# Tail of the MoE block: the TensorE schedule that adds the last expert pair's rows into PSUM ahead of the turned token rows

A Trainium2 kernel in raw Bass, reviewed for correctness before it was run.

## The reference

~~~python
import math, functools
import jax, jax.numpy as jnp
from jax import lax
import numpy as np
D_MODEL = 1024
BATCH = 1
SEQ = 512
DEPTH = 1
DEC_BATCH = 8
DEC_SEQ = 4
PAST_LEN = 1024
PAGE_SIZE = 128
EPS = 1e-6
SSD_HEAD_DIM = 64
SSD_INNER = D_MODEL
SSD_HEADS = SSD_INNER // SSD_HEAD_DIM
SSD_GROUPS = 4
SSD_HPG = SSD_HEADS // SSD_GROUPS
SSD_STATE = 128
SSD_CONV = 4
SSD_CHUNK = 128
SSD_CONV_DIM = SSD_INNER + 2 * SSD_GROUPS * SSD_STATE
ATT_HEADS = 8
ATT_HEAD_DIM = 128
ATT_KV_HEADS = 2
ATT_GROUP = ATT_HEADS // ATT_KV_HEADS
IDX_HEADS = 8
IDX_DIM = 64
TOPK_MAX = 256
Q_BLOCK = 128
N_BUCKETS = 32
MAX_DISTANCE = 128
SC_WIDTH = D_MODEL
SC_KERNEL = 3
N_EXPERT_GROUPS = 4
EXPERTS_PER_GROUP = 8
N_EXPERTS = N_EXPERT_GROUPS * EXPERTS_PER_GROUP
EXPERT_FF = 256
TOP_K_EXPERTS = 2
IN_SIZES = (SSD_INNER, SSD_CONV_DIM, SSD_HEADS,
            ATT_HEADS * ATT_HEAD_DIM, ATT_KV_HEADS * ATT_HEAD_DIM, ATT_KV_HEADS * ATT_HEAD_DIM,
            IDX_HEADS * IDX_DIM, IDX_DIM, IDX_HEADS,
            SC_WIDTH, SC_WIDTH, SC_WIDTH,
            3 * D_MODEL)
N_IN = sum(IN_SIZES)
kernel_name = "hybrid_ssd_dsa_shortconv_hmoe_step"
F32 = jnp.float32
def rms_norm(x, w):
    xf = x.astype(F32)
    y = xf * lax.rsqrt(jnp.mean(xf * xf, axis=-1, keepdims=True) + EPS)
    return (y * w.astype(F32)).astype(x.dtype)
def ada_modulation(c, w, b):
    m = jax.nn.silu(c) @ w + b
    return jnp.split(m[:, None, :], 6, axis=-1)
def causal_dwconv(u, prev, w):
    k = w.shape[0]
    n = u.shape[1]
    full = jnp.concatenate([prev.astype(u.dtype), u], axis=1)
    out = sum(full[:, i:i + n] * w[i] for i in range(k))
    return out, full[:, full.shape[1] - (k - 1):]
def t5_bucket(dist):
    n = jnp.maximum(dist, 0)
    max_exact = N_BUCKETS // 2
    large = max_exact + (jnp.log(jnp.maximum(n, 1).astype(F32) / max_exact)
                         / math.log(MAX_DISTANCE / max_exact) * (N_BUCKETS - max_exact)).astype(jnp.int32)
    large = jnp.minimum(large, N_BUCKETS - 1)
    return jnp.where(n < max_exact, n, large)
def ssd_scan(x, dt, a, bm, cm, h0, chunk):
    b, l, g, j, p = x.shape
    n = bm.shape[-1]
    c = l // chunk
    dt = dt.astype(F32)
    adt = (dt * a).reshape(b, c, chunk, g, j)
    xdt = (x.astype(F32) * dt[..., None]).reshape(b, c, chunk, g, j, p)
    bm = bm.astype(F32).reshape(b, c, chunk, g, n)
    cm = cm.astype(F32).reshape(b, c, chunk, g, n)
    cs = jnp.cumsum(adt, axis=2)
    causal = jnp.tril(jnp.ones((chunk, chunk), dtype=bool))
    seg = cs[:, :, :, None] - cs[:, :, None, :]
    decay_ls = jnp.exp(jnp.where(causal[None, None, :, :, None, None], seg, -jnp.inf))
    cb = jnp.einsum('bclgn,bcsgn->bclsg', cm, bm)
    y_diag = jnp.einsum('bclsgj,bcsgjp->bclgjp', cb[..., None] * decay_ls, xdt)
    decay_to_end = jnp.exp(cs[:, :, -1:] - cs)
    chunk_states = jnp.einsum('bcsgn,bcsgj,bcsgjp->bcgjpn', bm, decay_to_end, xdt)
    chunk_decay = jnp.exp(cs[:, :, -1])
    def step(h, inp):
        st, dec = inp
        return h * dec[..., None, None] + st, h
    h_final, h_in = lax.scan(step, h0.astype(F32),
                             (jnp.moveaxis(chunk_states, 1, 0), jnp.moveaxis(chunk_decay, 1, 0)))
    h_in = jnp.moveaxis(h_in, 0, 1)
    y_off = jnp.einsum('bclgn,bcgjpn,bclgj->bclgjp', cm, h_in, jnp.exp(cs))
    return (y_diag + y_off).reshape(b, l, g, j, p), h_final
def ssd_mixer(z, xbc, dt_raw, conv_prev, h0, conv_w, conv_b, dt_bias, a_log, d_skip, norm_w):
    b, l, _ = z.shape
    xbc, conv_new = causal_dwconv(xbc, conv_prev, conv_w)
    xbc = jax.nn.silu(xbc + conv_b)
    xs, bm, cm = jnp.split(xbc, [SSD_INNER, SSD_INNER + SSD_GROUPS * SSD_STATE], axis=-1)
    dt = jax.nn.softplus(dt_raw.astype(F32) + dt_bias.astype(F32))
    a = -jnp.exp(a_log.astype(F32))
    chunk = SSD_CHUNK if l % SSD_CHUNK == 0 else l
    xs5 = xs.reshape(b, l, SSD_GROUPS, SSD_HPG, SSD_HEAD_DIM)
    y, h_final = ssd_scan(xs5, dt.reshape(b, l, SSD_GROUPS, SSD_HPG), a.reshape(SSD_GROUPS, SSD_HPG),
                          bm.reshape(b, l, SSD_GROUPS, SSD_STATE), cm.reshape(b, l, SSD_GROUPS, SSD_STATE),
                          h0.reshape(b, SSD_GROUPS, SSD_HPG, SSD_HEAD_DIM, SSD_STATE), chunk)
    y = y + d_skip.astype(F32).reshape(SSD_GROUPS, SSD_HPG, 1) * xs5.astype(F32)
    gy = (y.reshape(b, l, SSD_INNER) * jax.nn.silu(z.astype(F32))).reshape(b, l, SSD_GROUPS, -1)
    gy = gy * lax.rsqrt(jnp.mean(gy * gy, axis=-1, keepdims=True) + EPS)
    out = (gy.reshape(b, l, SSD_INNER) * norm_w.astype(F32)).astype(z.dtype)
    return out, conv_new, h_final.reshape(b, SSD_HEADS, SSD_HEAD_DIM, SSD_STATE).astype(z.dtype)
def indexer_topk(qi, wi, ki, q_pos, k_pos, topk):
    s = jax.nn.relu(jnp.einsum('bqhd,bld->bqlh', qi, ki).astype(F32) * IDX_DIM ** -0.5)
    score = jnp.einsum('bqlh,bqh->bql', s, wi.astype(F32)) * IDX_HEADS ** -0.5
    score = jnp.where(k_pos[None, None, :] <= q_pos[None, :, None], score, -jnp.inf)
    _, idx = lax.top_k(score, topk)
    return idx
def attend_selected(q, k_sel, v_sel, key_pos, q_pos, rel_bias):
    b, nq = q.shape[:2]
    nsel = k_sel.shape[2]
    qg = q.reshape(b, nq, ATT_KV_HEADS, ATT_GROUP, ATT_HEAD_DIM)
    logits = jnp.einsum('bqhgd,bqnhd->bqhgn', qg, k_sel).astype(F32) * ATT_HEAD_DIM ** -0.5
    dist = q_pos[None, :, None] - key_pos
    bias = rel_bias[t5_bucket(dist)].astype(F32)
    bias = bias.reshape(b, nq, nsel, ATT_KV_HEADS, ATT_GROUP).transpose(0, 1, 3, 4, 2)
    valid = (dist >= 0)[:, :, None, None, :]
    p = jax.nn.softmax(jnp.where(valid, logits + bias, -jnp.inf), axis=-1).astype(v_sel.dtype)
    out = jnp.einsum('bqhgn,bqnhd->bqhgd', p, v_sel)
    return out.reshape(b, nq, ATT_HEADS * ATT_HEAD_DIM)
def dsa_prompt(q, k, v, qi, ki, wi, rel_bias):
    b, s = q.shape[:2]
    topk = min(TOPK_MAX, s // 4)
    nb = s // Q_BLOCK
    k_pos = jnp.arange(s, dtype=jnp.int32)
    take = jax.vmap(lambda arr, ix: arr[ix])
    def blk(args):
        i, qb, qib, wib = args
        q_pos = i * Q_BLOCK + jnp.arange(Q_BLOCK, dtype=jnp.int32)
        idx = indexer_topk(qib, wib, ki, q_pos, k_pos, topk)
        return attend_selected(qb, take(k, idx), take(v, idx), idx, q_pos, rel_bias)
    to_blocks = lambda a: a.reshape(b, nb, Q_BLOCK, *a.shape[2:]).swapaxes(0, 1)
    out = lax.map(blk, (jnp.arange(nb, dtype=jnp.int32), to_blocks(q), to_blocks(qi), to_blocks(wi)))
    return out.swapaxes(0, 1).reshape(b, s, ATT_HEADS * ATT_HEAD_DIM)
def dsa_sample(q, k, v, qi, ki, wi, cache_k, cache_v, cache_kidx, page_table, rel_bias):
    b, n_new = q.shape[:2]
    past = page_table.shape[1] * PAGE_SIZE
    total = past + n_new
    topk = min(TOPK_MAX, total // 4)
    q_pos = past + jnp.arange(n_new, dtype=jnp.int32)
    k_pos = jnp.arange(total, dtype=jnp.int32)
    ki_past = cache_kidx[page_table].reshape(b, past, IDX_DIM).astype(ki.dtype)
    idx = indexer_topk(qi, wi, jnp.concatenate([ki_past, ki], axis=1), q_pos, k_pos, topk)
    in_past = (idx < past)[..., None, None]
    pidx = jnp.minimum(idx, past - 1)
    phys = jax.vmap(lambda pt, ix: pt[ix])(page_table, pidx // PAGE_SIZE)
    off = pidx % PAGE_SIZE
    nidx = jnp.clip(idx - past, 0, n_new - 1)
    take = jax.vmap(lambda arr, ix: arr[ix])
    k_sel = jnp.where(in_past, cache_k[phys, off].astype(k.dtype), take(k, nidx))
    v_sel = jnp.where(in_past, cache_v[phys, off].astype(v.dtype), take(v, nidx))
    return attend_selected(q, k_sel, v_sel, idx, q_pos, rel_bias)
def hier_moe(h, wg, we, w_gate, w_up, w_down):
    b, l, _ = h.shape
    pg = jax.nn.softmax((h @ wg).astype(F32), axis=-1)
    g_sel = jnp.argmax(pg, axis=-1)
    pg_sel = jnp.max(pg, axis=-1)
    fine = (h @ we).astype(F32).reshape(b, l, N_EXPERT_GROUPS, EXPERTS_PER_GROUP)
    gidx = jnp.broadcast_to(g_sel[..., None, None], (b, l, 1, EXPERTS_PER_GROUP))
    pf = jax.nn.softmax(jnp.take_along_axis(fine, gidx, axis=2)[:, :, 0], axis=-1)
    top_p, top_i = lax.top_k(pf, TOP_K_EXPERTS)
    wts = pg_sel[..., None] * top_p / jnp.sum(top_p, axis=-1, keepdims=True)
    expert_id = g_sel[..., None] * EXPERTS_PER_GROUP + top_i
    combine = jnp.sum(jax.nn.one_hot(expert_id, N_EXPERTS, dtype=F32) * wts[..., None], axis=-2).astype(h.dtype)
    gate = jnp.einsum('bld,edf->blef', h, w_gate)
    up = jnp.einsum('bld,edf->blef', h, w_up)
    act = jax.nn.silu(gate) * up * combine[..., None]
    return jnp.einsum('blef,efd->bld', act, w_down)
def parallel_mixer(h, lw, attend, ssm_conv_prev, ssm_h0, sc_conv_prev):
    b, l, _ = h.shape
    split_at = np.cumsum(IN_SIZES)[:-1].tolist()
    (z, xbc, dt_raw, q, k, v, qi, ki, wi, gb, gc, hv, gate_logits) = jnp.split(h @ lw['w_in'], split_at, axis=-1)
    y_a, ssm_conv_new, ssm_h = ssd_mixer(z, xbc, dt_raw, ssm_conv_prev, ssm_h0, lw['ssm_conv_w'], lw['ssm_conv_b'],
                                         lw['ssm_dt_bias'], lw['ssm_a_log'], lw['ssm_d'], lw['ssm_norm_w'])
    k = k.reshape(b, l, ATT_KV_HEADS, ATT_HEAD_DIM)
    v = v.reshape(b, l, ATT_KV_HEADS, ATT_HEAD_DIM)
    y_b = attend(q.reshape(b, l, ATT_HEADS, ATT_HEAD_DIM), k, v, qi.reshape(b, l, IDX_HEADS, IDX_DIM), ki, wi)
    u, sc_conv_new = causal_dwconv(gc * hv, sc_conv_prev, lw['sc_conv_w'])
    y_c = gb * u
    g_a, g_b, g_c = jnp.split(jax.nn.sigmoid(gate_logits), 3, axis=-1)
    merged = g_a * (y_a @ lw['w_out_ssm']) + g_b * (y_b @ lw['w_out_att']) + g_c * (y_c @ lw['w_out_sc'])
    return merged @ lw['w_o'], (k, v, ki, ssm_h, ssm_conv_new, sc_conv_new)
def layer_forward(x, c, lw, attend, ssm_conv_prev, ssm_h0, sc_conv_prev):
    shift1, scale1, gate1, shift2, scale2, gate2 = ada_modulation(c, lw['ada_w'], lw['ada_b'])
    h = rms_norm(x, lw['norm1_w']) * (1 + scale1) + shift1
    mix, new_state = parallel_mixer(h, lw, attend, ssm_conv_prev, ssm_h0, sc_conv_prev)
    x = x + gate1 * mix
    h = rms_norm(x, lw['norm2_w']) * (1 + scale2) + shift2
    x = x + gate2 * hier_moe(h, lw['router_group_w'], lw['router_expert_w'], lw['exp_w_gate'], lw['exp_w_up'], lw['exp_w_down'])
    return x, new_state
def setup_inputs(seed: int = 0) -> dict:
    key = jax.random.key(seed)
    ks = iter(jax.random.split(key, 40))
    nrm = lambda shape, scale: jax.random.normal(next(ks), shape, F32) * scale
    n_pages = PAST_LEN // PAGE_SIZE
    n_pool = (DEC_BATCH * n_pages * 5) // 4
    page_table = jax.random.permutation(next(ks), n_pool)[:DEC_BATCH * n_pages].reshape(DEC_BATCH, n_pages).astype(jnp.int32)
    dt0 = jnp.exp(jax.random.uniform(next(ks), (DEPTH, SSD_HEADS)) * (math.log(0.1) - math.log(1e-3)) + math.log(1e-3))
    return {
        'x_prompt': nrm((BATCH, SEQ, D_MODEL), 1.0),
        'x_sample': nrm((DEC_BATCH, DEC_SEQ, D_MODEL), 1.0),
        'c_prompt': nrm((BATCH, D_MODEL), 1.0),
        'c_sample': nrm((DEC_BATCH, D_MODEL), 1.0),
        'cache_k': nrm((DEPTH, n_pool, PAGE_SIZE, ATT_KV_HEADS, ATT_HEAD_DIM), 1.0),
        'cache_v': nrm((DEPTH, n_pool, PAGE_SIZE, ATT_KV_HEADS, ATT_HEAD_DIM), 1.0),
        'cache_kidx': nrm((DEPTH, n_pool, PAGE_SIZE, IDX_DIM), 1.0),
        'state_ssm': nrm((DEPTH, DEC_BATCH, SSD_HEADS, SSD_HEAD_DIM, SSD_STATE), 0.3),
        'state_ssm_conv': nrm((DEPTH, DEC_BATCH, SSD_CONV - 1, SSD_CONV_DIM), 1.0),
        'state_sc_conv': nrm((DEPTH, DEC_BATCH, SC_KERNEL - 1, SC_WIDTH), 1.0),
        'page_table': page_table,
        'ada_w': nrm((DEPTH, D_MODEL, 6 * D_MODEL), 0.5 * D_MODEL ** -0.5),
        'ada_b': nrm((DEPTH, 6 * D_MODEL), 0.01),
        'norm1_w': 1.0 + nrm((DEPTH, D_MODEL), 0.01),
        'norm2_w': 1.0 + nrm((DEPTH, D_MODEL), 0.01),
        'w_in': nrm((DEPTH, D_MODEL, N_IN), D_MODEL ** -0.5),
        'ssm_conv_w': nrm((DEPTH, SSD_CONV, SSD_CONV_DIM), SSD_CONV ** -0.5),
        'ssm_conv_b': nrm((DEPTH, SSD_CONV_DIM), 0.01),
        'ssm_dt_bias': dt0 + jnp.log(-jnp.expm1(-dt0)),
        'ssm_a_log': jnp.log(jax.random.uniform(next(ks), (DEPTH, SSD_HEADS), minval=1.0, maxval=16.0)),
        'ssm_d': 1.0 + nrm((DEPTH, SSD_HEADS), 0.1),
        'ssm_norm_w': 1.0 + nrm((DEPTH, SSD_INNER), 0.01),
        'sc_conv_w': nrm((DEPTH, SC_KERNEL, SC_WIDTH), SC_KERNEL ** -0.5),
        'rel_bias': nrm((N_BUCKETS, ATT_HEADS), 0.5),
        'w_out_ssm': nrm((DEPTH, SSD_INNER, D_MODEL), SSD_INNER ** -0.5),
        'w_out_att': nrm((DEPTH, ATT_HEADS * ATT_HEAD_DIM, D_MODEL), (ATT_HEADS * ATT_HEAD_DIM) ** -0.5),
        'w_out_sc': nrm((DEPTH, SC_WIDTH, D_MODEL), SC_WIDTH ** -0.5),
        'w_o': nrm((DEPTH, D_MODEL, D_MODEL), D_MODEL ** -0.5),
        'router_group_w': nrm((DEPTH, D_MODEL, N_EXPERT_GROUPS), D_MODEL ** -0.5),
        'router_expert_w': nrm((DEPTH, D_MODEL, N_EXPERTS), D_MODEL ** -0.5),
        'exp_w_gate': nrm((DEPTH, N_EXPERTS, D_MODEL, EXPERT_FF), D_MODEL ** -0.5),
        'exp_w_up': nrm((DEPTH, N_EXPERTS, D_MODEL, EXPERT_FF), D_MODEL ** -0.5),
        'exp_w_down': nrm((DEPTH, N_EXPERTS, EXPERT_FF, D_MODEL), EXPERT_FF ** -0.5),
        'final_norm_w': 1.0 + nrm((D_MODEL,), 0.01),
    }
def reference(x_prompt, x_sample, c_prompt, c_sample, cache_k, cache_v, cache_kidx, state_ssm, state_ssm_conv,
              state_sc_conv, page_table, ada_w, ada_b, norm1_w, norm2_w, w_in, ssm_conv_w, ssm_conv_b, ssm_dt_bias,
              ssm_a_log, ssm_d, ssm_norm_w, sc_conv_w, rel_bias, w_out_ssm, w_out_att, w_out_sc, w_o,
              router_group_w, router_expert_w, exp_w_gate, exp_w_up, exp_w_down, final_norm_w):
    xp, xs = x_prompt, x_sample
    bp = xp.shape[0]
    prompt_rows = [[] for _ in range(6)]
    sample_rows = [[] for _ in range(6)]
    prompt_attn = functools.partial(dsa_prompt, rel_bias=rel_bias)
    for l in range(DEPTH):
        lw = {'ada_w': ada_w[l], 'ada_b': ada_b[l], 'norm1_w': norm1_w[l], 'norm2_w': norm2_w[l], 'w_in': w_in[l],
              'ssm_conv_w': ssm_conv_w[l], 'ssm_conv_b': ssm_conv_b[l], 'ssm_dt_bias': ssm_dt_bias[l],
              'ssm_a_log': ssm_a_log[l], 'ssm_d': ssm_d[l], 'ssm_norm_w': ssm_norm_w[l], 'sc_conv_w': sc_conv_w[l],
              'w_out_ssm': w_out_ssm[l], 'w_out_att': w_out_att[l], 'w_out_sc': w_out_sc[l], 'w_o': w_o[l],
              'router_group_w': router_group_w[l], 'router_expert_w': router_expert_w[l],
              'exp_w_gate': exp_w_gate[l], 'exp_w_up': exp_w_up[l], 'exp_w_down': exp_w_down[l]}
        xp, st_p = layer_forward(
            xp, c_prompt, lw, prompt_attn,
            jnp.zeros((bp, SSD_CONV - 1, SSD_CONV_DIM), xp.dtype),
            jnp.zeros((bp, SSD_HEADS, SSD_HEAD_DIM, SSD_STATE), xp.dtype),
            jnp.zeros((bp, SC_KERNEL - 1, SC_WIDTH), xp.dtype))
        sample_attn = functools.partial(dsa_sample, cache_k=cache_k[l], cache_v=cache_v[l], cache_kidx=cache_kidx[l],
                                        page_table=page_table, rel_bias=rel_bias)
        xs, st_s = layer_forward(xs, c_sample, lw, sample_attn, state_ssm_conv[l], state_ssm[l], state_sc_conv[l])
        for i in range(6):
            prompt_rows[i].append(st_p[i])
            sample_rows[i].append(st_s[i])
    y_prompt = rms_norm(xp, final_norm_w)
    y_sample = rms_norm(xs, final_norm_w)
    k_p, v_p, kidx_p, ssm_p, ssm_conv_p, sc_conv_p = [jnp.stack(r) for r in prompt_rows]
    k_s, v_s, kidx_s, ssm_s, ssm_conv_s, sc_conv_s = [jnp.stack(r) for r in sample_rows]
    return (y_prompt, y_sample, k_p, v_p, kidx_p, ssm_p, ssm_conv_p, sc_conv_p,
            k_s, v_s, kidx_s, ssm_s, ssm_conv_s, sc_conv_s)
_drawn_inputs = setup_inputs
def setup_inputs(seed=0):
    import zlib
    import numpy as np
    out = dict(_drawn_inputs(seed))
    spreads = {}
    factors = {'cache_k': 8.15,
     'cache_kidx': 3.376,
     'norm1_w': 4.181,
     'norm2_w': 7.771,
     'ssm_conv_b': 11.56,
     'ssm_d': 5.34,
     'ssm_norm_w': 21.919,
     'rel_bias': 3.667,
     'final_norm_w': 175.109}
    for name, (base, spread) in spreads.items():
        noise = np.random.default_rng([zlib.crc32(name.encode()), seed]).standard_normal(out[name].shape)
        drawn = base * np.exp(spread * noise) if base else spread * noise
        out[name] = __import__('jax').numpy.asarray(drawn.astype(out[name].dtype))
    for name, factor in factors.items():
        out[name] = (out[name] * factor).astype(out[name].dtype)
    return out
~~~

## The kernel before

This version passed the check below.

Parts that the change does not touch are left out, as marked.

~~~python
from collections import defaultdict
from contextlib import ExitStack
import numpy as np
import concourse.bass as bass
from concourse import mybir
F32 = mybir.dt.float32
I32 = mybir.dt.int32
U32 = mybir.dt.uint32
ACT = mybir.ActivationFunctionType
ALU = mybir.AluOpType
AX = mybir.AxisListType.X
P = 128
D = 1024
DC = D // P
SEQ = 512
QT = SEQ // P
NB, NS = 8, 4
NEW = NB * NS
NT = SEQ + NEW
HALF = NT // 2
NSEQ = 1 + NB
PAGE = 128
PAGES = 8
PAST = PAGE * PAGES
POOL = 80
KEYS = PAST + NEW
H_ATT, DH, KV = 8, 128, 2
GRP = H_ATT // KV
H_IDX, D_IDX = 8, 64
TOPK_P, TOPK_S = min(256, SEQ // 4), min(256, (PAST + NS) // 4)
H_SSD, P_SSD, N_SSD, G_SSD = 16, 64, 128, 4
HPG = H_SSD // G_SSD
XBC = 16
K_SSD, K_SC = 4, 3
SEG_P, SEG_S = K_SSD - 1 + SEQ, K_SSD - 1 + NS
W_XB = SEG_P + NB * SEG_S
SSEG_P, SSEG_S = K_SC - 1 + SEQ, K_SC - 1 + NS
W_SC = SSEG_P + NB * SSEG_S
NE, FF = 32, 256
NG, EPG = 4, 8
NP = NE // 2
CAP = 64
ROUNDS = -(-(SEQ + NB * NS) // CAP)
NO_ROW = 4 * NT
EPS = 1e-6
NEG_ADD = -1e30
NOT_KEY = -1e38
CHOSEN = -3e38
REL = 384
REL_TOP = 255
RING = 8
T_ADA = 0
T_KI = 16
T_QI = T_KI + 1
T_K = T_QI + 4
T_V = T_K + 2
T_Q = T_V + 2
T_Z = T_Q + 8
T_SHORT = T_Z + 48 + 32
T_MERGE = T_SHORT + 16
T_O = T_MERGE + 32
T_END = T_O + 8
# ... lines 63 to 66 left out
O_Z, O_XBC, O_DT, O_Q, O_K, O_V, O_QI, O_KI, O_WI, O_GB, O_GC, O_HV, O_GATE = (
# ... lines 68 to 106 left out
CONST_AT = {}
# ... lines 108 to 111 left out
CONST_W = _at
PARAM_AT = {}
# ... lines 114 to 120 left out
PARAM_W = _at
# ... lines 122 to 140 left out
def build(nc, ins, outs):
    ctx = ExitStack()
    with ctx:
        in_use = []
        def sem(name):
            in_use.append(nc.alloc_semaphore(name=name))
# ... lines 147 to 155 left out
        A = Arena(ctx.enter_context(nc.sbuf_tensor("arena", [P, size], F32)), size)
# ... lines 157 to 201 left out
        psum = ctx.enter_context(nc.psum_tensor("psum", [P, 8, 512], F32))
        pair = [psum[:, 2 * i:2 * i + 2, 0:HALF] for i in range(4)]
        QUARTERS = tuple((NEW * j, NEW) for j in range(4))
        QUARTER = NT // 4
# ... lines 206 to 221 left out
        rel_dram = nc.dram_tensor("rel_dram", [H_ATT, P, REL + 1], F32).ap()
        short_dram = nc.dram_tensor("short_dram", [8, P, NT], F32).ap()
# ... lines 224 to 319 left out
        cs_dram = nc.dram_tensor("cs_dram", [P, P], F32).ap()
        y_rows = nc.dram_tensor("y_rows", [2 * NT, D], F32).ap()
# ... lines 322 to 345 left out
        TWO = [(T_QI, qiT[:, 0:2, :]), (T_QI + 2, qiT[:, 2:4, :]), (T_K, kT)] + [
# ... lines 347 to 353 left out
        page_tab = ctx.enter_context(nc.sbuf_tensor("page_tab", [1, NB * PAGES], I32))
# ... lines 355 to 360 left out
        IDX_UNITS = [(qt, h) for qt in range(1, QT) for h in range(H_IDX)]
        IDX_AT = [6 * (j // 2) + 4 * (j % 2) for j in range(9)]
        s_kiout = sem("index_keys_out")
        s_smps, s_smout, s_kidup = sem("small_turned"), sem("small_out"), sem("index_keys_twice")
        KC = [(0, 512), (512, 512), (1024, NEW)]
        ROWS_BANK, TURN_BANK = (6, 7, 4, 5), (6, 6, 7, 4)
        with nc.Block() as block:
# ... lines 368 to 708 left out
            LX = W_XB - 3
            LS = W_SC - 2
# ... lines 711 to 726 left out
            FIRST_OUTS = outs_written[0]
# ... lines 728 to 731 left out
            A_UNITS = [(qt, h) for qt in range(QT) for h in range(H_ATT)]
            NU = len(A_UNITS)
            N_MAIN = 48
            A0 = 6
            N_SEVEN = 24
            XB_FIRST = 12
            Z_FIRST = 20
            XB_ROWS = [*range(4, 16), *range(4)]
# ... lines 740 to 748 left out
            CONVS = {34: 1, 36: 1, 38: 1, 39: 1, 40: 1, 41: 2, 42: 1, 43: 2, 44: 1, 45: 2, 46: 1, 47: 2}
# ... lines 750 to 1056 left out
            def _(dve):
# ... lines 1058 to 1174 left out
                PROMPT_ROUNDS = (3, 3, 2, 2, 2, 2, 2)
                NEW_ROUNDS = (3, 2, 2, 3, 2, 2, 3, 3, 3, 3, 2, 2, 2)
                N_NEW = len(PROMPT_ROUNDS) + len(NEW_ROUNDS)
# ... lines 1178 to 1224 left out
            LAST_OUTS = outs_written[0]
# ... lines 1226 to 1479 left out
        EARLY = 6
        early_x, early_b = A.at(a_x, 8, NT), A.at(a_xb + 12 * W_XB, 2 * EARLY - 8, NT)
        early = [early_x[:, i, :] for i in range(8)] + [early_b[:, i, :] for i in range(2 * EARLY - 8)]
        N_HALF = 4 * EARLY
# ... lines 1484 to 1493 left out
        C_UNITS = [(i, g) for i in range(QT) for g in range(G_SSD)]
        NCU = len(C_UNITS)
# ... lines 1496 to 1514 left out
        MADE_XDT, MADE_ARGS, MADE_DECAYED, MADE_MIX, MADE_Y = range(1, 6)
        NEW_TURNED, NEW_DECAYS, NEW_CARRIED, NEW_CB, NEW_OFF, NEW_Y = range(1, 7)
# ... lines 1517 to 1524 left out
        SPREAD = NB * (NEW + NS)
# ... lines 1526 to 1549 left out
        LATE = 8 - EARLY
        N_SEVEN = 8
        SWAPPED = (1, 0)
        T_SEVEN = T_MERGE + 16
# ... lines 1554 to 1583 left out
        with nc.Block() as block:
# ... lines 1585 to 2208 left out
            XG = 4
# ... lines 2210 to 2212 left out
            BLOCKS, SLOTS, LEAD = 3 * NP, 8, 4
# ... lines 2214 to 2220 left out
            W_BLK = 4 * D
# ... lines 2222 to 2260 left out
            NR = 5
            W_LG = NE + 8
# ... lines 2263 to 2297 left out
            h2_rows = nc.dram_tensor("h2_rows", [NT, D], F32).ap()
# ... lines 2299 to 2715 left out
                    for p in range(NP):
                        if p == NP - 1:
                            down(r, p - 1)
                        gate_up(r, p)
                        if p + 1 < NP:
                            turn_x(r, p + 1)
                        if 0 < p < NP - 1:
                            down(r, p - 1)
                        turn_act(r, p)
                        if p == 4:
                            pe.wait_ge(s_oh, r * 4 + 2)
                            turn_slots(r, range(4))
                        if p == 5:
                            pe.wait_ge(s_oh, r * 4 + 3)
                            turn_slots(r, (4,))
                        if p == 9:
                            pe.wait_ge(s_oh, r * 4 + 4)
                            slots(r + 2, 0)
                            slots(r + 2, 1)
                    down(r, NP - 1)
                    pe.wait_ge(s_yo, r * NP + (NP + 1))
            @block.scalar
            def _(act):
                with act.Fori(0, rounds(act)) as r:
                    for p in range(NP):
                        k = p % 2
                        act.wait_ge(s_gu, r * NP + (p + 1 + LEAD))
                        act.activation(sil[:, k, :], psum[:, 2 + k, 0:FF], ACT.Silu).then_inc(s_silu12, 1)
                        act.wait_ge(s_aps, r * NP + (p + 1))
                        act.activation(actT[:, k, :], psum[:, 6, 0:2 * P], ACT.Copy).then_inc(s_asb, 1)
            @block.vector
            def _(dve):
                def mix(r, p):
                    k = p % 2
                    dve.wait_ge(s_silu12, r * NP + (p + 1))
                    dve.tensor_tensor(actb[:, k, :], sil[:, k, :], psum[:, 2 + k, FF:2 * FF],
                                      ALU.mult).then_inc(s_act, 1)
                def y_out(r, p):
                    k = p % 2
                    dve.wait_ge(s_dn, r * NP + (p + 1 + LEAD))
                    if k:
                        dve.wait_ge(scat[1], r * (8 * NP) + (p // 2 + 1) * 16)
                    elif p:
                        dve.wait_ge(scat[0], r * (8 * NP) + p // 2 * 16)
                    if p == 1:
                        dve.tensor_copy(tab_last, tab_i[:, NP - 1:NP])
                    dve.tensor_scalar(yst[:, k, :].rearrange("p (a n) -> p a n", n=512), psum[:, 4:6, :],
                                      wtab[:, p:p + 1], None, ALU.mult).then_inc(s_yo, 1)
                def one_hot_slots():
                    dve.tensor_tensor(slot_of, const("iota").unsqueeze(1).to_broadcast([P, 2 * NR, CAP]),
                                      rank.unsqueeze(2).to_broadcast([P, 2 * NR, CAP]),
                                      ALU.is_equal).then_inc(s_onehot, 1)
                def x_out(r, p):
                    dve.wait_ge(s_xps, r * NP + (p + XG + 1))
                    dve.tensor_tensor(xgT[:, p % 2, :].rearrange("p (c n) -> p c n", n=P),
                                      psum[:, 0:2, :].rearrange("p a (c n) -> p (a c) n", n=P),
                                      mods[:, 24:32, 0:1].to_broadcast([P, DC, P]), ALU.add).then_inc(s_xsb, 1)
                def last_slots(r):
                    tiles = [(i, P if i < 4 else NEW, e) for i in range(NR) for e in range(2)]
                    for i, m, e in tiles:
                        last = dve.tensor_scalar(tok_slot[i][0:m, CAP * e:CAP * e + CAP], slot_of[0:m, i, :],
                                                 of_last[0:m, i, e:e + 1], None, ALU.mult)
                    last.then_inc(s_oh, 1)
                    dve.wait_ge(s_oh, r * 4 + 1)
                    for i, m, e in tiles:
                        at = tok_slot[i][0:m, CAP * e:CAP * e + CAP]
                        last = dve.scalar_tensor_tensor(at, slot_of[0:m, NR + i, :], of_last[0:m, NR + i, e:e + 1], at,
                                                        ALU.mult, ALU.add)
                    last.then_inc(s_oh, 1)
                def places(n):
                    dve.wait_ge(s_tabps, n)
                    dve.tensor_scalar(tabf, psum[:, 7, 0:NP], float(NO_ROW), None, ALU.add).then_inc(s_tabf, 1)
                    dve.wait_ge(s_tabf, n)
                    dve.tensor_copy(tab_i, tabf).then_inc(s_tabi, 1)
                    dve.wait_ge(s_tabi, n)
                    dve.tensor_scalar(gat_i, tab_i, 1, None, ALU.logical_shift_right).then_inc(s_idx, 1)
                def weights(n):
                    dve.wait_ge(s_tabw, n)
                    dve.tensor_copy(wtab, psum[:, 7, NP:2 * NP]).then_inc(s_wtab, 1)
                    dve.wait_ge(s_wtab, n)
                link = link_of(dve, v_link12)
                bc = lambda a, *s: a.to_broadcast([P, *s])
                dve.wait_ge(s_hs11, 2)
                one_hot_slots()
                dve.wait_ge(s_rank, 2)
                link(dve.tensor_reduce(mx[:, 0:1], psum[:, 2, 0:NE], AX, ALU.max))
                link(dve.scalar_tensor_tensor(mx[:, 1:ROUNDS], const("iota")[:, 1:ROUNDS], float(CAP),
                                              bc(mx[:, 0:1], ROUNDS - 1), ALU.mult, ALU.is_lt))
                link(dve.tensor_reduce(mx[:, 0:1], mx[:, 1:ROUNDS], AX, ALU.add))
                link(dve.tensor_scalar(mx[:, 0:1], mx[:, 0:1], 1.0, None, ALU.add))
                dve.tensor_copy(rounds_i, mx[:, 0:1]).then_inc(s_slot, 1)
                dve.tensor_tensor(gexp, lg[:, :, NE:NE + NG], bc(g8[:, :, 0:1], NR, NG),
                                  ALU.subtract).then_inc(s_gi, 1)
                dve.tensor_tensor(p2, e8[:, :, 1], e8[:, :, 0], ALU.subtract).then_inc(s_pe2o, 1)
                places(1)
                dve.wait_ge(s_ge, 1)
                link(dve.tensor_reduce(gsum, gexp, AX, ALU.add))
                dve.wait_ge(s_pe2, 1)
                link(dve.scalar_tensor_tensor(mx[:, 0:NR], p2, 1.0, gsum, ALU.add, ALU.mult))
                link(dve.reciprocal(wcol[:, 0, :], mx[:, 0:NR]))
                link(dve.tensor_tensor(wcol[:, 1, :], wcol[:, 0, :], p2, ALU.mult))
                for k in range(2):
                    last = dve.tensor_tensor(pick[:, 1, NR * k:NR * k + NR], full[k],
                                             bc(wcol[:, k, :].unsqueeze(2), NR, NE), ALU.mult)
                last.then_inc(s_pickw, 1)
                weights(1)
                dve.memset(tok_slot[4], 0.0)
                link(dve.memset(tab_last_f, float(NO_ROW)))
                dve.tensor_scalar(of_last, pick[:, 0, :, NE - 2:NE], 0.0, None, ALU.is_lt)
                link(dve.tensor_copy(tab_last, tab_last_f))
                dve.sem_inc(s_act, 2)
                dve.sem_inc(s_yo, 1)
                dve.sem_inc(s_xsb, 1)
                with dve.Fori(0, rounds(dve)) as r:
                    x_out(r, 0)
                    for p in range(NP):
                        if p == NP - 1:
                            y_out(r, p - 1)
                        mix(r, p)
                        if p + 1 < NP:
                            x_out(r, p + 1)
                        if 0 < p < NP - 1:
                            y_out(r, p - 1)
                        if p == 3:
                            last_slots(r)
                        if p == 5:
                            dve.wait_ge(s_ohp, r * 2 + 1)
                            dve.tensor_copy(slot_tok[:, 0:SEQ], psum[:, 7, :]).then_inc(s_oh, 1)
                        if p == 6:
                            dve.wait_ge(s_ohp, r * 2 + 2)
                            dve.tensor_copy(slot_tok[:, SEQ:NT], psum[:, 7, 0:NEW]).then_inc(s_oh, 1)
                        if p == 8:
                            dve.tensor_scalar(rank, rank, float(-CAP), None, ALU.add).then_inc(s_rankdown, 1)
                            dve.wait_ge(s_rankdown, r + 1)
                            one_hot_slots()
                    y_out(r, NP - 1)
                    dve.wait_ge(s_round, r + 2)
                    places(r + 2)
                    weights(r + 2)
            s_yc, s_pe13, s_yres, s_sq13, s_std13, s_y13, s_r13 = (sem(n) for n in (
                "y_rows_added", "tail_products_done", "y_residual", "squares3", "std3", "y_ready", "rstd3_ready"))
            PE13_SUMS, PE13_SPREAD = (9, 11), (10, 12)
            v_link13 = v_link6
            s_yrs = [sem(f"y_rows_loaded{i}") for i in range(NR)]
            yr = A.at(a_q, NR, 2 * D)
            sq13 = A.at(a_w, DC, NT)
            rq13 = A.at(a_w + DC * NT, QUARTER)
            tmp13 = A.at(a_w + DC * NT + QUARTER, DC, NEW)
            LOADED = (0, 4, 1, 2, 3)
            TURNED = (0, 1, 2, 4, 3)
            PART = ((0, 64, 0), (256, 72, 64))
            SUMS = (1, 4)
            def part_quarters(ap, h):
                lo, n, _ = PART[h]
                return ap[:, lo:lo + 4 * n].rearrange("p (q n) -> p q n", q=4)
            def turned(c, i):
                if i == 4:
                    return psum[:, 0, c * NEW:c * NEW + NEW]
                at = c % 2 * 256 + i % 2 * P
                return psum[:, 4 * (i // 2) + c // 2, at:at + P]
            @block.sync
            def _(sp):
                sp.wait_ge(s_scattered, 1)
                for i in LOADED:
                    m = P if i < 4 else NEW
                    sp.dma_start(yr[0:m, i, :], y_rows[2 * i * P:2 * i * P + 2 * m, :].rearrange(
                        "(p w) n -> p (w n)", w=2)).then_inc(s_yrs[i], 16)
                for h in range(2):
                    lo, hi = PART[h][0], PART[h][0] + 4 * PART[h][1]
                    for c in range(0, DC, 2):
                        sp.wait_ge(s_y13, DC * h + c + 2)
                        write(sp, outs["y"][:, c:c + 2, lo:hi], sq13[:, c:c + 2, lo:hi])
                sp.wait_ge(s_out, outs_written[0])
            @block.tensor
            def _(pe):
                def part_sums(h, c):
                    lo, n, at = PART[h]
                    pe.wait_ge(s_sq13, DC * h + c + 1)
                    if h and c == 0:
                        pe.wait_ge(s_yres, DC + 1 + 2)
                    for q in range(4):
                        mm = pe.matmul(psum[32 * q:32 * q + 32, SUMS[h], 0:n], lhsT=const("ones")[:, 0:32],
                                       rhs=sq13[:, c, lo + q * n:lo + q * n + n], start=(c == 0), stop=(c == DC - 1))
                    if c == DC - 1:
                        mm.then_inc(s_pe13, 1)
                def part_spread(h):
                    _, n, at = PART[h]
                    pe.wait_ge(s_r13, h + 1)
                    for q in range(4):
                        mm = pe.matmul(psum[:, 4 * h + q, 0:n],
                                       lhsT=const("ident")[32 * q:32 * q + 32, 32 * q:32 * q + 1].to_broadcast([32, P]),
                                       rhs=rq13[32 * q:32 * q + 32, at:at + n], start=True, stop=True)
                    mm.then_inc(s_pe13, 1)
                def last_pair(half):
                    for c in range(DC):
                        out, rhs = ((psum[:, 0, c * NEW:c * NEW + NEW], slot_tok[:, SEQ:NT]) if half == 2 else
                                    (psum[:, 4 * half + c // 2, c % 2 * 256:c % 2 * 256 + 256],
                                     slot_tok[:, 256 * half:256 * half + 256]))
                        pe.matmul(out, lhsT=yst[:, 1, c * P:c * P + P], rhs=rhs,
                                  start=(c == 0 if half == 2 else c % 2 == 0), stop=False, skip_group_check=True)
                for i in TURNED:
                    m = P if i < 4 else NEW
                    if i == 0:
                        last_pair(0)
                    pe.wait_ge(s_yc, {0: 1, 4: 2, 1: 3, 2: 4, 3: 5}[i])
                    if i == 2:
                        last_pair(1)
                    if i == 4:
                        pe.wait_ge(s_yres, 2)
                        last_pair(2)
                    for c in range(DC):
                        mm = pe.matmul(turned(c, i), lhsT=yr[0:m, i, c * P:c * P + P], rhs=const("ident", m)[:, 0:m],
                                       start=False, stop=True, skip_group_check=True)
                        if i == 3 and c % 2:
                            mm.then_inc(s_pe13, 1)
                    if i != 3:
                        mm.then_inc(s_pe13, 1)
                for c in range(DC):
                    part_sums(0, c)
                for c in range(DC):
                    if c == 4:
                        part_spread(0)
                    part_sums(1, c)
                part_spread(1)
            @block.scalar
            def _(act):
                def root(h):
                    _, n, at = PART[h]
                    act.wait_ge(s_pe13, PE13_SUMS[h])
                    act.activation(rq13[:, at:at + n], psum[:, SUMS[h], 0:n], ACT.Sqrt, bias=eps_col[:, 0:1],
                                   scale=1.0 / D).then_inc(s_std13, 1)
                act.wait_ge(s_scattered, 1)
                act.activation(rq13[:, 0:1], eps_col[:, 0:1], ACT.Sqrt)
                for c in range(DC):
                    act.wait_ge(s_yres, c + 1)
                    act.activation(sq13[:, c, 0:256], xT[:, c, 0:256], ACT.Square).then_inc(s_sq13, 1)
                for c in range(DC):
                    if c == 2:
                        root(0)
                    act.wait_ge(s_yres, DC + 1 + c + 1)
                    act.activation(sq13[:, c, 256:NT], xT[:, c, 256:NT], ACT.Square).then_inc(s_sq13, 1)
                root(1)
            @block.vector
            def _(dve):
                link = link_of(dve, v_link13)
                def rows_added(i):
                    m = P if i < 4 else NEW
                    dve.wait_ge(s_yrs[i], 16)
                    a, b = yr[0:m, i, 0:D], yr[0:m, i, D:2 * D]
                    dve.tensor_tensor(a, a, b, ALU.add).then_inc(s_yc, 1)
                def residual(half, a, b):
                    for c in range(a, b):
                        dve.wait_ge(s_pe13, 2 if half == 0 else 5 + c // 2)
                        dst = xT[:, c, 256 * half:256 * half + 256]
                        src = psum[:, 4 * half + c // 2, c % 2 * 256:c % 2 * 256 + 256]
                        dve.scalar_tensor_tensor(dst, src, mods[:, 40 + c, 0:1], dst, ALU.mult,
                                                 ALU.add).then_inc(s_yres, 1)
                def inverse(h):
                    _, n, at = PART[h]
                    dve.wait_ge(s_std13, h + 1)
                    dve.reciprocal(rq13[:, at:at + n], rq13[:, at:at + n]).then_inc(s_r13, 1)
                def final(h, a, b):
                    _, n, at = PART[h]
                    dve.wait_ge(s_pe13, PE13_SPREAD[h])
                    for c in range(a, b):
                        dve.scalar_tensor_tensor(part_quarters(sq13[:, c, :], h), part_quarters(xT[:, c, :], h),
                                                 param("final")[:, c:c + 1], psum[:, 4 * h:4 * h + 4, 0:n],
                                                 ALU.mult, ALU.mult).then_inc(s_y13, 1)
                for i in LOADED[0:4]:
                    rows_added(i)
                residual(0, 0, 4)
                rows_added(3)
                residual(0, 4, DC)
                dve.wait_ge(s_pe13, 4)
                by_token = lambda a: a.rearrange("p c (b t) -> p c b t", t=NS)
                link(dve.tensor_tensor(
                    by_token(tmp13), psum[:, 0, 0:DC * NEW].rearrange("p (c b t) -> p c b t", b=NB, t=NS),
                    mods[:, 40:48, 1:NSEQ].unsqueeze(3).to_broadcast([P, DC, NB, NS]), ALU.mult))
                dve.tensor_tensor(xT[:, :, SEQ:NT], xT[:, :, SEQ:NT], tmp13, ALU.add).then_inc(s_yres, 1)
                residual(1, 0, 5)
                inverse(0)
                residual(1, 5, DC)
                final(0, 0, 5)
                inverse(1)
                final(0, 5, DC)
                final(1, 0, DC)
def inputs_of(x_prompt, x_sample, c_prompt, c_sample, cache_k, cache_v, cache_kidx, state_ssm, state_ssm_conv,
              state_sc_conv, page_table, ada_w, ada_b, norm1_w, norm2_w, w_in, ssm_conv_w, ssm_conv_b,
              ssm_dt_bias, ssm_a_log, ssm_d, ssm_norm_w, sc_conv_w, rel_bias, w_out_ssm, w_out_att, w_out_sc,
              w_o, router_group_w, router_expert_w, exp_w_gate, exp_w_up, exp_w_down, final_norm_w):
    f = lambda a: np.asarray(a)
    def cols(v):
        v = f(v)
        return v.reshape(-1, P).T
    def tiles(w):
        w = f(w)
        return w.reshape(DC, P, -1, P).transpose(2, 1, 0, 3).reshape(-1, P, DC * P)
    wi = f(w_in)[0]
    def cut(at, n):
        return tiles(wi[:, at:at + n])
    narrow = np.concatenate([wi[:, O_KI:O_KI + D_IDX], wi[:, O_DT:O_DT + H_SSD], wi[:, O_WI:O_WI + H_IDX],
                             np.zeros((D, P - D_IDX - 24), wi.dtype)], 1)
    c_, h_, b_ = cut(O_GC, D), cut(O_HV, D), cut(O_GB, D)
    gates = [cut(O_GATE + i * D, D) for i in range(3)]
    projections = [tiles(f(w)[0]) for w in (w_out_ssm, w_out_att, w_out_sc)]
    ada = f(ada_w)[0].reshape(4, 2, P, 12, 512).transpose(3, 0, 2, 1, 4).reshape(48, P, DC * P)
    xbc, z = cut(O_XBC, 2048), cut(O_Z, D)
    main = np.concatenate([np.stack([c_, h_, b_], 1).reshape(24, P, D), xbc[4:], xbc[:4], z[2:], z[:2]], 0)
    main = np.concatenate([main.reshape(8, 6, P, D), ada[T_KI:].reshape(8, 4, P, D)], 1).reshape(80, P, D)
    stream = [ada[:T_KI], tiles(narrow), cut(O_QI, 512),
              cut(O_K, 256), cut(O_V, 256), cut(O_Q, D), main,
              np.stack([projections[2], gates[2]], 1).reshape(16, P, D),
              np.stack([projections[1], gates[1]], 1).reshape(16, P, D),
              np.concatenate([gates[0].reshape(4, 2, P, D), projections[0].reshape(4, 2, P, D)], 1).reshape(16, P, D),
              tiles(f(w_o)[0])]
    weights = np.concatenate(stream, 0)
    assert weights.shape[0] == T_END
    def feat(a):
        return f(a).reshape(-1, DC, P).transpose(2, 1, 0)
    x = np.concatenate([f(x_prompt).reshape(SEQ, D), f(x_sample).reshape(NEW, D)], 0)
    c = np.concatenate([f(c_prompt), f(c_sample)], 0)
    router = np.concatenate([f(router_expert_w)[0], f(router_group_w)[0]], 1)
    rel = np.zeros((P, H_ATT), np.float32)
    rel[:32] = f(rel_bias)
    part = {
        "ada_b": cols(f(ada_b)[0]), "norm1": cols(f(norm1_w)[0]), "norm2": cols(f(norm2_w)[0]),
        "final": cols(final_norm_w),
        "conv_w": f(ssm_conv_w)[0].reshape(K_SSD, XBC, P).transpose(2, 1, 0).reshape(P, -1),
        "conv_b": cols(f(ssm_conv_b)[0]),
        "sc_w": f(sc_conv_w)[0].reshape(K_SC, 8, P).transpose(2, 1, 0).reshape(P, -1),
        "dt_bias": np.broadcast_to(f(ssm_dt_bias), (P, H_SSD)), "a_log": np.broadcast_to(f(ssm_a_log), (P, H_SSD)),
        "d_skip": cols(np.repeat(f(ssm_d)[0], P_SSD)), "ssm_norm": cols(f(ssm_norm_w)[0]), "rel_bias": rel,
        "c": feat(c).reshape(P, -1), "router": router.reshape(DC, P, 36).transpose(1, 0, 2).reshape(P, -1),
        "conv_prev": f(state_ssm_conv)[0].reshape(NB, 3, XBC, P).transpose(3, 2, 0, 1).reshape(P, -1),
        "sc_prev": f(state_sc_conv)[0].reshape(NB, 2, 8, P).transpose(3, 2, 0, 1).reshape(P, -1),
    }
    params = np.concatenate([part[n] for n in PARAM_AT], 1)
    assert params.shape == (P, PARAM_W)
    ck, cv, ci = f(cache_k)[0], f(cache_v)[0], f(cache_kidx)[0]
    pages_k = ck.transpose(0, 3, 2, 1).reshape(POOL, P, KV * PAGE)
    pages_v = cv.reshape(POOL, PAGE, KV * DH)
    pages_i = ci.transpose(0, 2, 1)
    state = f(state_ssm)[0].transpose(3, 0, 1, 2).reshape(N_SSD, NB * D)
    w_gu = np.stack([f(exp_w_gate)[0], f(exp_w_up)[0]], 1)
    w_gu = w_gu.reshape(NE, 2, 2, DC // 2, P, FF).transpose(0, 4, 2, 1, 3, 5).reshape(NE, P, 2 * DC * FF)
    w_down = f(exp_w_down)[0].reshape(NE, 2, P, D).transpose(0, 2, 1, 3).reshape(NE, P, 2 * D)
    arrays = {"weights": weights, "params": params, "consts": np.concatenate(list(shape_constants().values()), 1),
              "x": feat(x), "pages_k": pages_k, "pages_v": pages_v, "pages_i": pages_i, "state": state,
              "page_table": f(page_table).reshape(1, -1), "w_gu": w_gu, "w_down": w_down}
    return {k: np.ascontiguousarray(v) for k, v in arrays.items()}
OUTS = {"y": (P, DC, NT), "k": (P, 2, NT), "v": (P, 5, 256), "ki": (D_IDX, NT), "ssm_p": (N_SSD, D),
        "conv": (P, XBC, 27), "sc_conv": (P, 8, 18), "ssm_s": (N_SSD, NB * D)}
def launch(nc, arrays):
    ins = {k: nc.dram_tensor(f"in_{k}", a.shape, mybir.dt.from_np(a.dtype), kind="ExternalInput").ap()
           for k, a in arrays.items()}
    outs = {k: nc.dram_tensor(f"out_{k}", s, F32, kind="ExternalOutput").ap() for k, s in OUTS.items()}
    build(nc, ins, outs)
def kernel(**inputs):
    import concourse.bacc as _bacc
    from concourse.bass_utils import run_bass_kernel_spmd as _run
    arrays = inputs_of(**inputs)
    nc = _bacc.Bacc("TRN2", target_bir_lowering=False, num_devices=1)
    launch(nc, arrays)
    r = _run(nc, [{f"in_{k}": a for k, a in arrays.items()}], core_ids=[0]).results[0]
    o = {k: r[f"out_{k}"] for k in OUTS}
    y = o["y"].transpose(2, 1, 0).reshape(NT, D)
    k = o["k"].transpose(2, 1, 0)
    ki = o["ki"].T
    v = o["v"].transpose(1, 0, 2).reshape(5 * P, KV, DH)
    ssm_p = o["ssm_p"].reshape(N_SSD, H_SSD, P_SSD).transpose(1, 2, 0)
    ssm_s = o["ssm_s"].reshape(N_SSD, NB, H_SSD, P_SSD).transpose(1, 2, 3, 0)
    conv = o["conv"].transpose(2, 1, 0).reshape(27, XBC * P)
    sc = o["sc_conv"].transpose(2, 1, 0).reshape(18, D)
    c = np.ascontiguousarray
    return (c(y[:SEQ].reshape(1, SEQ, D)), c(y[SEQ:].reshape(NB, NS, D)),
            c(k[:SEQ].reshape(1, 1, SEQ, KV, DH)), c(v[:SEQ].reshape(1, 1, SEQ, KV, DH)),
            c(ki[:SEQ].reshape(1, 1, SEQ, D_IDX)), c(ssm_p[None, None]), c(conv[:3][None, None]),
            c(sc[:2][None, None]), c(k[SEQ:].reshape(1, NB, NS, KV, DH)),
            c(v[SEQ:SEQ + NEW].reshape(1, NB, NS, KV, DH)), c(ki[SEQ:].reshape(1, NB, NS, D_IDX)),
            c(ssm_s[None]), c(conv[3:].reshape(1, NB, 3, XBC * P)), c(sc[2:].reshape(1, NB, 2, D)))
~~~

## The change

In the last round, the last expert pair is not scattered to DRAM. It is multiplied by a one-hot slot matrix straight into the PSUM banks where the token rows are later turned and accumulated. Its operands, `yst[:, 1, ...]` and `slot_tok`, are complete when the expert loop ends, so the change issues both prompt halves at once, before the first wait on the loaded and summed rows. TensorE then works while the `y_rows` loads are in flight, and the turning loop keeps only the new-token part.

~~~diff
--- before.py
+++ after.py
@@ -2912,15 +2912,13 @@
                                     (psum[:, 4 * half + c // 2, c % 2 * 256:c % 2 * 256 + 256],
                                      slot_tok[:, 256 * half:256 * half + 256]))
                         pe.matmul(out, lhsT=yst[:, 1, c * P:c * P + P], rhs=rhs,
                                   start=(c == 0 if half == 2 else c % 2 == 0), stop=False, skip_group_check=True)
+                last_pair(0)
+                last_pair(1)
                 for i in TURNED:
                     m = P if i < 4 else NEW
-                    if i == 0:
-                        last_pair(0)
                     pe.wait_ge(s_yc, {0: 1, 4: 2, 1: 3, 2: 4, 3: 5}[i])
-                    if i == 2:
-                        last_pair(1)
                     if i == 4:
                         pe.wait_ge(s_yres, 2)
                         last_pair(2)
                     for c in range(DC):
~~~

## The check

The check is the build for the chip, then a run in the instruction-level simulator with its race detector on. The run must end, and the outputs must be finite and agree with the reference within bounds. The ways it can end:

A. it passes
B. a data race: two accesses to the same memory (SBUF, PSUM or DRAM) that nothing orders, a PSUM bank conflict among them
C. a semaphore race: a wait that different increments can meet, or an increment or clear that is not ordered with a wait and can change what the wait sees
D. deadlock or hang: instructions wait on each other for ever, whether the build finds the cycle, the simulator stops, or the run times out
E. NaN or inf turns up in an output or on the way
F. wrong values: finite, but they differ from the reference by more than the check allows
G. a read of memory that was never written or still holds another tile's data, or an access out of bounds
H. the build refuses the kernel: no space, an operand or instruction that the hardware rules do not allow, or a check of the builder such as low-precision accumulation
I. the chip stops the program with an error

## The review, before the run

**What moves.** `last_pair(0)` already ran before any `s_yc` wait, so its position does not change. `last_pair(1)` used to run at `i == 2`, after `pe.wait_ge(s_yc, 4)`. Now TensorE reaches it with only the expert loop's own waits behind it. The question is what that `s_yc` wait used to order.

**Operands.** `yst[:, 1]` is written by `y_out(r, NP - 1)`, since 15 % 2 = 1. `s_yo` starts at 1 and gains NP per round, and the loop ends with `pe.wait_ge(s_yo, r * NP + (NP + 1))`, so that write is finished. `slot_tok` is covered by `pe.wait_ge(s_oh, r * 4 + 4)` at `p == 9`: `last_slots` gives two increments and the two copies one each. Both are safe.

**Banks 0 to 3 (`last_pair(0)`).** The earlier readers are `x_out`, the Silu and `mix`. All precede the final `y_out` on VectorE or through its semaphores. Safe, and as before.

**Banks 4 and 5.** The last reader is `y_out(r, NP - 1)`, covered by `s_yo`. Safe.

**Bank 6.** ScalarE copies it into `actT`. The last `down` consumes `actT`, and `y_out` waits for that `down` through `s_dn`. Safe.

**Bank 7.** This is the least trustworthy place. `last_pair(1)` writes `psum[:, 4 + c // 2, ...]`, so c = 6 writes bank 7 columns 0:256 and c = 7 columns 256:512.

In the same bank, `slots(r + 2, 0)` and `slots(r + 2, 1)` at `p == 9` leave the next round's tables, in the last round too. VectorE reads them at the end of its loop body, in this order:
- `y_out(r, NP - 1)`, which raises `s_yo`
- `dve.wait_ge(s_round, r + 2)`
- `places(r + 2)`, reading `psum[:, 7, 0:NP]`
- `weights(r + 2)`, reading `psum[:, 7, NP:2 * NP]`

These reads cover columns 0:32, inside the range that c = 6 overwrites. The final `s_yo` increment comes before both reads, so TensorE's last wait proves nothing about them. `s_tabps` and `s_tabw` run from producer to reader and do not protect a later overwrite. `s_tabf`, `s_tabi`, `s_idx` and `s_wtab` follow the reads, but TensorE waits on none of them between the loop and `last_pair(1)`.

Within the loop, the next round's `turn_slots` is protected by `s_oh`, because `last_slots` follows `weights` on VectorE. After the loop, the first such edge was `s_yc`, raised in `rows_added` after `weights`. The old `last_pair(1)` stood behind it; the new one does not. The engine functions belong to one Block, and the tail's own waits on `s_scattered` show that no barrier separates it from the loop.

**Timing.** Eight matmuls of `last_pair(0)` and six of `last_pair(1)` come before the c = 6 write, so VectorE may often finish first. But it must first pass `s_round`, whose timing TensorE does not know. Elapsed time is not ordering, and a race detector needs an edge. The Trainium skill's PSUM page also says that a TensorE write and a VectorE read in one bank and quadrant at the same time are a collision.

**Values.** The tables read in the last round serve a round that never runs, so output damage is unlikely. That does not remove the unordered access.

**Rest of the tail.** Accumulation flags hold: even c starts each bank, odd c uses fresh columns, and the turned rows add with `start=False`. `last_pair(2)` still waits for `s_yres` 2 before reusing bank 0. `s_pe13` counts are unchanged at 1 to 4, then four for `i == 3`, then sums and spreads 9 to 12. No wait was added and the moved matmuls of `last_pair(1)` raise no semaphore, so no cycle can form. Shapes are unchanged.

Chances: A 9%, B 83%, C 2%, D 1%, E 1%, F 2%, G 1%, H 1%, I 0%.

Forecast: B

## The result

The version failed with a data race.

~~~text
PsumBankConflict: PSUM bank conflict (core 0): PE WRITE(psum) and the earlier DVE READ(psum) both use PSUM bank 7, partitions 0-31, and nothing orders them: the earlier instruction is DVE instruction #1332 and engine PE is only synchronized with DVE instructions through #1328. Two engines may not access one 2048-byte PSUM bank within the same 32-partition quadrant at the same time, reads included and whether or not their bytes overlap (here partitions 0-127 on DVE and 0-127 on PE): the bank is one single-ported RAM per partition and the hardware does not arbitrate. On trn2 the NEFF runs to completion and NRT reports TRAINIUM_NC_ERROR_TYPE_PSUM_COLLISION (NRT_EXEC_COMPLETED_WITH_ERR, code 1004), a colliding read can return corrupted data and a colliding Activation or DVE write is mostly dropped; measured for every pairing of a PE write, an Activation read or write and a DVE read or write in one block, clean across quadrants and across banks. Order the two with a semaphore wait, or put them on different banks. (neuron-cc's scheduler fences such pairs, in a pass concourse does not run; Tile serializes the accesses to each PSUM bank.)
Prior Instruction I-12393 : DVE TensorCopy wait:S[weights_in_psum]>=R[DVE_tmp_12383] out=[dt.float32@arena_set+52726:[[53120, 128], [1, 16]]] in=[dt.float32@psum_set+3600:[[4096, 128], [1, 16]]]  update:S[weights_out]++1
Current Instruction I-12438 :  PE Matmult out=[dt.float32@psum_set+3584:[[4096, 128], [1, 256]]] in=[dt.float32@arena_set+800:[[53120, 128], [1, 256]], dt.float32@arena_set+34838:[[53120, 128], [1, 128]]] start_tensor_calc=True stop_tensor_calc=False tile_size=(128, 128) tile_position=(0, 0) 
~~~

## The repair

A later version passed the same check. Against the failing version:

~~~diff
--- before.py
+++ after.py
@@ -2908,21 +2908,22 @@
                     mm.then_inc(s_pe13, 1)
                 def last_pair(half):
                     for c in range(DC):
                         out, rhs = ((psum[:, 0, c * NEW:c * NEW + NEW], slot_tok[:, SEQ:NT]) if half == 2 else
                                     (psum[:, 4 * half + c // 2, c % 2 * 256:c % 2 * 256 + 256],
                                      slot_tok[:, 256 * half:256 * half + 256]))
                         pe.matmul(out, lhsT=yst[:, 1, c * P:c * P + P], rhs=rhs,
                                   start=(c == 0 if half == 2 else c % 2 == 0), stop=False, skip_group_check=True)
                 last_pair(0)
-                last_pair(1)
                 for i in TURNED:
                     m = P if i < 4 else NEW
+                    if i == 1:
+                        last_pair(1)
                     pe.wait_ge(s_yc, {0: 1, 4: 2, 1: 3, 2: 4, 3: 5}[i])
                     if i == 4:
                         pe.wait_ge(s_yres, 2)
                         last_pair(2)
                     for c in range(DC):
                         mm = pe.matmul(turned(c, i), lhsT=yr[0:m, i, c * P:c * P + P], rhs=const("ident", m)[:, 0:m],
                                        start=False, stop=True, skip_group_check=True)
                         if i == 3 and c % 2:
                             mm.then_inc(s_pe13, 1)
~~~

## Why

The moved line is `last_pair(1)`. In the failing version it runs straight after `last_pair(0)`, before any `s_yc` wait. For `half` = 1 it writes `psum[:, 4 * half + c // 2, ...]`. At c = 6 that is bank 7, columns 0:256. The message shows this write: `psum_set+3584` is 7 × 512, with 256 columns per partition, and `start_tensor_calc=True` fits the even c.

The other party is `weights(r + 2)` at the end of the VectorE loop body: `dve.tensor_copy(wtab, psum[:, 7, NP:2 * NP])`. With NP = 16 it reads columns 16:32 of bank 7, which is `psum_set+3600` with 16 elements. Its wait is against a register, so it is a call inside the loop and not `weights(1)` before it. It must be the last round's, because the next round's `y_out` would have ordered any earlier one.

On VectorE the round ends with `y_out(r, NP - 1)`, then `dve.wait_ge(s_round, r + 2)`, then `places` and `weights`. TensorE ends its loop on `pe.wait_ge(s_yo, r * NP + (NP + 1))`, which only that last `y_out` satisfies. After it VectorE issues three data instructions in `places` (`tabf`, `tab_i`, `gat_i`) and one copy in `weights`. If waits carry no numbers of their own, `y_out` is #1328 and the copy is #1332, exactly the pair in the message. TensorE therefore knows of `y_out` and of nothing later.

Before the change, `last_pair(1)` ran at `i == 2`, behind `pe.wait_ge(s_yc, 4)`. `s_yc` is raised only in `rows_added`, which VectorE reaches after the loop. That wait was meant for the summed rows, but it also ordered the table reads before bank 7 was overwritten.

The repair drops the hoisted `last_pair(1)` and calls it at `i == 1`, ahead of that trip's own wait. `TURNED` is `(0, 1, 2, 4, 3)`, so the trip `i == 0` has already passed `pe.wait_ge(s_yc, 1)`. The first increment of `s_yc` comes from `rows_added(0)`. `weights` ends with `dve.wait_ge(s_wtab, n)`, so the table copy is complete before VectorE goes on. `places` likewise waits on `s_tabf` after its read of bank 7. One `s_yc` increment is therefore a real edge after both reads, and the repair cures the fault rather than silencing the check.

The repair also keeps `last_pair(1)` one turning step earlier than the version that passed before the change. That step crosses no other use of banks 4 to 7: the rows turned for `i == 0` and `i == 1` go to banks 0 to 3, the reads of `residual(0, ...)` are of those banks too, and the later version passed the check. The hoisted `last_pair(0)` stays; it preceded every `s_yc` wait in the earlier version too and has nothing to do with the fault.

The `places` read of columns 0:16 lacked the same edge. The message names only the later read, so that half follows from the code. The run lists the read as the earlier instruction and does not show that the two overlapped in time. Whether anything uses the last round's `wtab`, `tab_i` or `gat_i` depends on lines left out.

## On a chip

It could do harm: the Trainium skill's PSUM page says that a TensorE write and a VectorE read in one bank and quadrant at the same time raise `PSUM_COLLISION`, end the run with status 1004 and can give the reader wrong data. Nothing orders the two on a chip either, but whether they meet in a given run depends on timing that nothing shown measures.

## The review in hindsight

The review was right in letter, bank and pair of accesses. The deciding step was to ask what the `s_yc` wait, which `last_pair(1)` no longer stood behind, had ordered besides its stated purpose, and then to read the VectorE loop past its last `s_yo` increment: "The final `s_yo` increment comes before both reads, so TensorE's last wait proves nothing about them."

It worked out that c = 6 lands on bank 7 columns 0:256 and that the tables sit in columns 0:32. The message gives the same write and the second half of those reads.

It also named `s_yc`, raised in `rows_added` after `weights`, as the missing edge, and the repair restores exactly that. Its statement that output damage is unlikely remains untested: the run stopped on the conflict, and what consumes the last round's tables is not shown.

## What to carry to other kernels

When an instruction is moved ahead of a wait, list everything that wait ordered, including earlier reads of the destination bank, not only the operand it was written for. At the end of a loop, compare the last semaphore the other engine waits for with the last access the first engine makes; a prefetch for a next round may also run in the last round, as it does here. In PSUM make this comparison per bank and quadrant, as the Trainium skill's PSUM page rules, since disjoint columns do not help.
